# A change to a kernel

A Trainium2 kernel in raw Bass for eight cores. Each change is traced through the code before it is run; then its result is given, and at the end why.

## The inputs

From the reference program:

~~~python
D_MODEL = 1024
BATCH = 4
SEQ = 4096
DEPTH = 4
DEC_BATCH = 8
DEC_SEQ = 32
PAST_LEN = 2048
CHUNK = 64
N_MIXERS = 4
EXPAND = 2
D_INNER = EXPAND * D_MODEL
MLP_BLOCK = 128
MLP_GROUPS = 8
MLP_GROUP_W = D_INNER // MLP_GROUPS
SCONV_W = 3
CCONV_W = 31
POOL_WINDOWS = (2, 4, 8, 16)
POOL_GROUPS = len(POOL_WINDOWS)
POOL_GROUP_W = D_INNER // POOL_GROUPS
POOL_HIST = max(POOL_WINDOWS) - 1
EPS = 1e-6
kernel_name = "hybrid_streaming_encoder_step"
def setup_inputs(seed: int = 0) -> dict:
    key = jax.random.key(seed)
    ks = jax.random.split(key, 32)
    f32 = jnp.float32
    D, E = D_MODEL, D_INNER
    def nrm(k, shape, scale=1.0):
        return jax.random.normal(k, shape, f32) * scale
    return {
        "x_prompt": nrm(ks[0], (BATCH, SEQ, D)),
        "x_sample": nrm(ks[1], (DEC_BATCH, DEC_SEQ, D)),
        "state_conv_b": nrm(ks[2], (DEC_BATCH, SCONV_W - 1, E)),
        "state_conv_c": nrm(ks[3], (DEC_BATCH, CCONV_W - 1, E), 0.5),
        "state_pool_d": nrm(ks[4], (DEC_BATCH, POOL_HIST, E)),
        "c_prompt": nrm(ks[5], (BATCH, D)),
        "c_sample": nrm(ks[6], (DEC_BATCH, D)),
        "w_ada": nrm(ks[7], (DEPTH, D, 3 * D), 0.5 * D ** -0.5),
        "b_ada": nrm(ks[8], (DEPTH, 3 * D), 0.02),
        "g_norm": 1.0 + nrm(ks[9], (DEPTH, D), 0.02),
        "w_in_a": nrm(ks[10], (D, 3 * E), D ** -0.5),
        "ln_a_g": 1.0 + nrm(ks[11], (E,), 0.02),
        "ln_a_b": nrm(ks[12], (E,), 0.02),
        "w_s_a": nrm(ks[13], (MLP_GROUPS, MLP_BLOCK, MLP_BLOCK), MLP_BLOCK ** -0.5),
        "b_s_a": 1.0 + nrm(ks[14], (MLP_GROUPS, MLP_BLOCK), 0.02),
        "w_out_a": nrm(ks[15], (E, D), E ** -0.5),
        "w_in_b": nrm(ks[16], (D, 4 * E), D ** -0.5),
        "w_conv_b": nrm(ks[17], (SCONV_W, E), SCONV_W ** -0.5),
        "w_out_b": nrm(ks[18], (E, D), E ** -0.5),
        "w_in_c": nrm(ks[19], (D, 3 * E), D ** -0.5),
        "w_conv_c": nrm(ks[20], (CCONV_W, E), CCONV_W ** -0.5),
        "b_conv_c": nrm(ks[21], (E,), 0.02),
        "ln_c_g": 1.0 + nrm(ks[22], (E,), 0.02),
        "ln_c_b": nrm(ks[23], (E,), 0.02),
        "w_out_c": nrm(ks[24], (E, D), E ** -0.5),
        "w_in_d": nrm(ks[25], (D, 2 * E), D ** -0.5),
        "w_pool_d": nrm(ks[26], (POOL_GROUPS, POOL_GROUP_W, POOL_GROUP_W), POOL_GROUP_W ** -0.5),
        "scale_pool_d": 1.0 + nrm(ks[27], (E,), 0.1),
        "w_out_d": nrm(ks[28], (E, D), E ** -0.5),
        "g_final": 1.0 + nrm(ks[29], (D,), 0.02),
    }
~~~

## The kernel

This version passes the check below. Parts that the changes do not touch are left out, as marked.

~~~python
import numpy as np
import concourse.bass as bass
import concourse.mybir as mybir
from concourse.bass_utils import run_bass_kernel_spmd
F32 = mybir.dt.float32
BF16 = mybir.dt.bfloat16
ALU = mybir.AluOpType
AF = mybir.ActivationFunctionType
AX = mybir.AxisListType.X
XY = mybir.AxisListType.XY
D = 1024
E = 2048
EPS = 1e-6
HALO = 50
# ... lines 15 to 29 stand in the diff
CST = [("c", 16), ("gn", 32), ("bada", 96), ("gf", 8), ("maskc", 1), ("invc", 64), ("prm", 128), ("st", 16 * 47)]
CST_OFF = {}
_o = 0
for _n, _w in CST:
    CST_OFF[_n] = (_o, _w)
    _o += _w
CST_W = _o
CST_HEAD = 16 + 32 + 96
def span(g, late):
    o = LATE if g == 0 and late else 0
    return HOFF[g] + o, NCOL[g] - o
def v3(v, a):
    return v.rearrange("p (a b) -> p a b", a=a)
def eorder(l):
    return [e for e in range(16) if e not in LAST[l]] + list(LAST[l])
class Signal:
    def __init__(self, nc, name, known):
        self.sem = nc.alloc_semaphore(name)
        self.n = 0
        self.at = {}
        self.known = known.get(name, {})
    def tick(self, *key, by=1):
        self.n += by
        self.at[key] = self.n
        return by
    def __getitem__(self, key):
        return self.known.get(key if isinstance(key, tuple) else (key,), 1)
class Pair:
    def __init__(self, known):
        self.turn = 0
        self.slot = {}
        self.out = {}
        self.held = {}
        self.known = known
    def take(self, key):
        self.turn ^= 1
        self.slot[key] = self.turn
        before = self.held.get(self.turn)
        self.held[self.turn] = key
        return self.turn, before
    def of(self, key):
        return self.known["slot"].get(key, 0)
# ... lines 72 to 76 left out
        self.sem = [nc.alloc_semaphore("ring_%d" % i) for i in range(NSLOT)]
# ... lines 78 to 88 left out
        free, place, count, after, k = list(range(NSLOT)), {}, [0] * NSLOT, {}, 0
# ... lines 90 to 112 left out
def build_program(known):
# ... lines 114 to 195 left out
    tmp = sb("tmp", TMPW)
# ... lines 197 to 211 left out
        i = ring.slot(spec)
        return ringT[:, i * 2048:(i + 1) * 2048]
    def whole(g, sl, late=False):
        return PSB[:, 3 * sl:3 * sl + 3, 0:span(g, late)[1] // 3]
    def pieces(g, sl, late=False):
        W = span(g, late)[1] // 3
        if g == 0:
            return [(PSB[:, 3 * sl:3 * sl + 3, 0:W], 0, span(0, late)[1], 3, 0)]
        t = NPA - 2 * W
        return [(PSB[:, 3 * sl:3 * sl + 2, 0:W], 0, 2 * W, 2, 0),
                (PSB[:, 3 * sl + 2, 0:t], 2 * W, t, 1, 0),
                (PSB[:, 3 * sl + 2, t:t + 32], NPA, 32, 1, 1)]
    def shp(ap, nb):
        return v3(ap, nb) if nb > 1 else ap
    def norm_of(l, g):
        gn, ln = (1, l) if g == 0 else (0, l + 1)
        return gn, ln, 1 if l == 2 else 0
    def norm_span(g, l):
        c0 = 0 if (l == 0 and g == 0) else span(g, l > 2)[0]
        n = XCOL[g] - c0
        return c0, n, n // 3
    def apply_plan(lag):
        return {4: (0, 1, 2), 5: (3, 4), 6: (5, 6), 7: (7,)} if lag else {3: (0,), 4: (1, 2), 5: (3, 4), 6: (5, 6), 7: (7,)}
    RB, QD = 0, 1152
    SCR = {0: 2560, 1: 6528, 3: 8000}
    GV, VN, JK, GBC, WR, LB, RBB, RBS, BBS = 0, 3072, 4096, 4608, 7680, 8192, 8448, 9472, 2048
    W32 = v3(tf(6656, 1024), 8)
    rs_f, rss_f = tf(VN, 1024), tf(JK, 256)
    biasL, biasR, biasRS = tb(LB, 512), tb(RBB, 2048), tb(RBS, 512)
    vn = tb(VN, 2048)
    wr = v3(tb(WR, 1024), 8)
    gbc = tf(GBC, 2048)
    outb = outP[2].rearrange("p a b -> p (a b)").bitcast(BF16)
    gvs, vns, wrs = wrep.bitcast(F32), outb[:, 0:512], v3(outb[:, 512:576], 2)
    w32s = v3(histG.rearrange("p a b -> p (a b)").bitcast(F32)[:, 0:64], 2)
    SO = 24
    fx = stat[:, 0:16]
    wrepT = v3(wrep, 16)
    def blocks0(g):
        if g == 0:
            return [(0, 0, HALO, XTRA)] + [(128 + 128 * i, HALO + 128 * i, 128, 0) for i in range(8)]
        return [(128 * i, 128 * i, 128, 0) for i in range(8)]
    def gvh(bi, hf):
        return tf(GV + ((2 * bi + hf) % 3) * 1024, 1024)
    def zt0(g, c):
        t = [0, 576, 1152, 1728] if g == 0 else [6656, RBB, RBB + 544]
        return tb(t[c % len(t)], NCOL[g]), len(t)
    def cut1(c):
        base = (c % 2) * 3264
        return base, base + 1088, base + 2176
    SIG, GB, RBUF, WD, SQ, YB = 0, (1088, 1664), (2240, 4480), (6720, 7232), 7744, (8320, 8896)
    ZS = [576 * i for i in range(6)]
    MEAN, RST, TT, FM, FV = 4544, 5632, (3456, 6720, 7808), 8896, 9280
    def geo2(g):
        NI = NCOL[g]
        NC = span(g, True)[1]
        WB = NC if g == 0 else NC + 30
        return NI, NC, NI - NC, NC // 2, WB // 2, WB // 2 + 12
    def even_odd(G, a, n, nb=1):
        return v3(G, 2)[:, :, a // 2:(a + n) // 2].rearrange("p r (b m) -> p b r m", b=nb)
    def pairs(ap, nb=1):
        if nb > 1 and len(ap.shape) == 3:
            return ap.rearrange("p b (m r) -> p b r m", r=2)
        return ap.rearrange("p (b m r) -> p b r m", b=nb, r=2)
    def conv_parts(WC):
        n1 = 352
        n2 = WC - n1
        return [(0, 0, 0, n1, 0), (0, 1, 0, n2, n1), (1, 2, 0, n1, 0), (1, 1, n2, n2, n1)]
    def conv_taps(ci):
        return tb(WD[ci], 1024)
    FOLDS = ((3, 2), (1, 0))
    def fold_specs(q):
        return [("pool", q), ("wT", 2 * q), ("wT", 2 * q + 1)], [("fold", 2 * q), ("fold", 2 * q + 1)]
    PV, SM, DL, PD, H3 = (0, 1152, 2304), (3456, 4608), (5760, 6848), 16, 15
    CORDER3 = [c for gq in (3, 2, 1, 0) for c in range(4 * gq, 4 * gq + 4)]
    pooled = tf(8512, 512)
    WL = NCOL[1] // 3
    QL = WL // 4
    sd_l, bd_l, mk_l = tf(1600, QL), tf(1728, WL), tf(2112, 4)
    def sq_l(d):
        return tb(2176 + 192 * d, WL)
    def tensor(h):
        bank = {}
        def weights(spec):
            ring.ask(spec)
            h.wait_ge(ring.sem[ring.slot(spec)], ring.landed(spec))
            return ring_ap(spec)
        def slot(key):
            sl, before = ps.take(key)
            if before is not None:
                h.wait_ge(*ps.emptied(before, signals))
            return sl
# ... lines 304 to 313 left out
        def inproj(key, g, w, ci, late=False):
            sl = slot(key)
            pr, W = in_pairs(g, w, ci, late)
            steps(sl, W, pr).then_inc(pe.sem, pe.tick(*key))
        def inproj_pair(l, keys, g, ws, late=False):
            sls, before = zip(*[ps.take(k) for k in keys])
            for lo, hi in ((0, HEAD_K), (HEAD_K, 8)):
# ... lines 321 to 379 left out
        def phase0(g):
            for it in range(8):
                spec = ("in0", it, g)
                if it == 0:
                    inproj_pair(0, [("u", g, 0), ("u", g, 1)], g, [(spec, 0), (spec, 1)])
                else:
                    w = v3(weights(spec), 8)
                    for ci in range(2):
                        inproj(("u", g, 2 * it + ci), g, w, ci)
                ring.drop(spec, pe.n)
                ada_hook(0, g, it)
# ... lines 391 to 394 left out
            nb = len(blocks)
            first_bank = notes["first_bank"][g] = 0 if ps.turn == 1 else 4
            def front(bi, nqs):
                hc = blocks[bi][0]
                b0 = first_bank if bi == 0 else 0
                for nq in nqs:
# ... lines 401 to 408 left out
                    for kh in range(2):
# ... lines 410 to 414 left out
                        if bi == nb - 1:
# ... lines 416 to 423 left out
            def back(bi):
# ... lines 425 to 429 left out
                else:
                    h.wait_ge(dve.sem, dve["mix", g, bi - 1, 3])
                if g == 1 and bi == 3:
                    h.wait_ge(dve.sem, dve["s8"])
                if g == 1 and bi == 4:
                    h.wait_ge(dve.sem, dve["mix", 1, "s", 3])
                mix_bias(bi, no, w0, biasR)
                for bk_ in range(4):
                    if bk_ % 2 == 0:
                        h.wait_ge(dve.sem, dve["vn", g, bi, bk_ // 2])
                    if bk_ == 0:
                        h.wait_ge(act.sem, act["wr", g, bi])
                    pv = v3(PSB[:, 4 + bk_, :], 4)
                    for i in range(4):
                        cc = bk_ * 4 + i
                        ins = h.matmul(pv[:, i, 0:no], lhsT=vn[0:128, cc * 128:(cc + 1) * 128], rhs=wr[0:128, cc // 2, w0:w0 + no],
                                       start=False, stop=True, skip_group_check=True)
                    ins.then_inc(pe.sem, pe.tick("mix", g, bi, bk_))
            def sample_front():
                h.wait_ge(act.sem, act["vg", 1, 2, 1])
                for kc in range(8):
                    for nq in range(4):
                        ins = h.matmul(PSB[32 * nq:32 * nq + 32, 2, :], lhsT=hT[:, kc, NPA:NPA + 32], rhs=v3(ring_ap(vspec[nq * 2 + kc // 4]), 4)[:, kc % 4, :],
                                       start=(kc == 0), stop=(kc == 7), skip_group_check=True)
                ins.then_inc(pe.sem, pe.tick("sv"))
            def sample_stats():
                h.wait_ge(dve.sem, dve["mix", 1, 2, 3])
                h.wait_ge(act.sem, act["ssq"])
                h.matmul(PSB[:, 7, 0:2], lhsT=qsum, rhs=stat[:, SO:SO + 2], start=True, stop=True).then_inc(pe.sem, pe.tick("sst"))
            def sample_back():
                h.wait_ge(dve.sem, dve["mix", 1, 3, 3])
                mix_bias("s", 32, 0, biasRS)
                h.wait_ge(dve.sem, dve["vns", 3])
                h.wait_ge(act.sem, act["wrs"])
                for i in range(4):
                    for bk_ in range(4):
                        r = 32 * bk_
                        ins = h.matmul(v3(PSB[:, 4 + bk_, :], 4)[:, i, 0:32], lhsT=vns[r:r + 32, i * 128:(i + 1) * 128], rhs=wrs[r:r + 32, i // 2, :],
                                       start=False, stop=True, skip_group_check=True)
                ins.then_inc(pe.sem, pe.tick("mix", 1, "s", 3))
            for bi in range(nb):
                front(bi, (0, 1))
                if g == 1 and bi == 4:
                    sample_stats()
                if g == 1 and bi == 5:
                    sample_back()
                front(bi, (2, 3))
                if bi:
                    back(bi - 1)
                if g == 1 and bi == 2:
                    sample_front()
            ada_hook(0, g, 8)
            ps.turn = 1
            ps.held = {}
            h.wait_ge(act.sem, act["vg", g, nb - 1, 1])
            for it in range(8):
# ... lines 486 to 495 stand in the diff
                ada_hook(0, g, 9 + it)
        def phase1(g):
            for it in range(8):
                specs = [("in1", b * 8 + it, g) for b in (1, 2, 3, 0)]
                for sp in specs:
                    ring.ask(sp)
                if it == 0:
                    inproj_pair(1, [("cg", g, 0), ("hv", g, 0)], g, [(specs[0], 0), (specs[1], 0)])
                for ci in range(2):
                    c = 2 * it + ci
                    for j, nm in enumerate(("cg", "hv", "z1", "bg")):
                        if c or j > 1:
                            w = weights(specs[j]) if ci == 0 else ring_ap(specs[j])
                            inproj((nm, g, c), g, v3(w, 8), ci)
                for sp, nm in zip(specs, ("cg", "hv", "z1", "bg")):
                    ring.drop(sp, pe.at[nm, g, 2 * it + 1])
                ada_hook(1, g, it)
        def fold(q, k):
            wspec, ospec = fold_specs(q)
            if k == 0:
                for sp in wspec:
                    weights(sp)
                for sp in ospec:
                    ring.ask(sp)
            wp = v3(ring_ap(wspec[0]), 4)
            sl = slot(("fold", q, k))
            for u in range(2):
                d = 2 * k + u
                for cc in range(4):
                    ins = h.matmul(PSB[:, 3 * sl + u, :], lhsT=v3(ring_ap(wspec[1 + cc // 2]), 2)[:, cc % 2, d * 128:(d + 1) * 128], rhs=wp[:, cc, :],
                                   start=(cc == 0), stop=(cc == 3))
            if k == 0:
                for fi in range(4):
                    for cc in range(4):
                        ins = h.matmul(PSB[:, 3 * sl + 2, 16 * fi:16 * fi + 15], lhsT=wp[:, cc, fi * 128:(fi + 1) * 128], rhs=hist3[:, 4 * q + cc, :],
                                       start=(cc == 0), stop=(cc == 3))
            ins.then_inc(pe.sem, pe.tick("fold", q, k))
            if k == 3:
                for sp in wspec + ospec:
                    ring.drop(sp, pe.n)
        def phase2(g):
            NI, NC, CO, HC, WC, RW = geo2(g)
# ... lines 538 to 552 left out
            def sums(c):
                h.wait_ge(act.sem, act["sq2", g, c])
                for src, b in ((ysT[:, c, 0:NC], 6), (tb(SQ, NC), 7)):
                    for q in range(3):
                        ins = h.matmul(PSB[32 * q:32 * q + 32, b, 0:W], lhsT=onesE, rhs=src[:, q * W:(q + 1) * W],
                                       start=(c == 0), stop=(c == 15), skip_group_check=True)
                ins.then_inc(pe.sem, pe.tick("sum2", g, c))
            def ztile(c):
                spec = ("in2", 16 + c // 2, g)
                w = v3(weights(spec) if c % 2 == 0 else ring_ap(spec), 8)
                inproj(("z2", g, c), g, w, c % 2, late=True)
                if c % 2:
                    ring.drop(spec, pe.n)
            def bcast(nm, src_o, sig, val):
                sl = slot((nm, g))
                h.wait_ge(sig.sem, val)
                for q in range(3):
                    ins = h.matmul(PSB[:, 3 * sl + q, 0:W], lhsT=sel[32 * q:32 * q + 32, :], rhs=tf(src_o, W)[32 * q:32 * q + 32, :],
                                   start=True, stop=True)
                ins.then_inc(pe.sem, pe.tick(nm, g))
            for i in range(16):
                specs = [("in2", i // 2, g), ("in2", 8 + i // 2, g)]
                for sp in specs:
                    ring.ask(sp)
                if i == 0:
                    inproj_pair(2, [("ag", g, 0), ("a", g, 0)], g, [(specs[1], 0), (specs[0], 0)])
                else:
                    for nm, sp in (("ag", specs[1]), ("a", specs[0])):
                        w = weights(sp) if i % 2 == 0 else ring_ap(sp)
                        inproj((nm, g, i), g, v3(w, 8), i % 2)
                if i % 2 == 1:
                    for sp, nm in zip(specs, ("a", "ag")):
                        ring.drop(sp, pe.at[nm, g, i])
                    ada_hook(2, g, i // 2)
                if i >= 2:
                    conv(i - 2)
                if i >= 5:
                    sums(i - 5)
            qa, qb = FOLDS[g]
            conv(14)
            ztile(0)
            sums(11)
# ... lines 595 to 603 stand in the diff
            ztile(2)
            sums(15)
            ztile(3)
            bcast("mean", FM, dve, dve["mean", g])
            ztile(4)
            fold(qb, 0)
            bcast("rstd", FV, act, act["root2", g])
            ztile(5)
            for c in range(2, 16):
                if c + 4 < 16:
                    ztile(c + 4)
                    ada_hook(2, g, c + 4)
                    if c + 4 in (7, 9, 11):
                        fold(qb, (c - 1) // 2)
        def phase3(g):
            for j, c in enumerate(CORDER3):
                specs = [("wpv", c // 2, g), ("in3", 8 + c // 2, g)]
                for sp in specs:
                    ring.ask(sp)
                if j == 0:
                    inproj_pair(3, [("pv", g, c), ("z3", g, c)], g, [(sp, c % 2) for sp in specs], True)
                else:
                    for nm, sp in (("pv", specs[0]), ("z3", specs[1])):
                        w = weights(sp) if j % 2 == 0 else ring_ap(sp)
                        inproj((nm, g, c), g, v3(w, 8), c % 2, late=True)
                if j % 2 == 1:
                    for sp, nm in zip(specs, ("pv", "z3")):
                        ring.drop(sp, pe.at[nm, g, c])
                    ada_hook(3, g, j // 2)
                    if g == 1 and j // 2 in (2, 4):
                        pooled_rows(j // 2 // 2 - 1)
        def pooled_rows(p):
            specs = [("in3", 4 * p + q) for q in range(4)]
            ws = [v3(weights(sp), 8) for sp in specs]
            h.wait_ge(dve.sem, dve["tail"])
            for kc in range(8):
                for q in range(4):
                    ins = h.matmul(PSB[32 * q:32 * q + 32, 6 + p, 0:256], lhsT=sc32[:, kc, :], rhs=ws[q][:, kc, :],
                                   start=(kc == 0), stop=(kc == 7), skip_group_check=True)
            ins.then_inc(pe.sem, pe.tick("rows", p))
            for sp in specs:
                ring.drop(sp, pe.n)
        def out_phase(l, g):
# ... lines 647 to 655 left out
            for lo, hi in zip(CUTS[l], CUTS[l][1:]):
# ... lines 657 to 752 left out
    def scalar(h):
# ... lines 754 to 759 left out
            q96 = tf(QD, norm_span(g, l)[2])[0:96, :]
            h.wait_ge(dve.sem, dve["rec", g, l])
            h.activation(out=q96, in_=q96, func=AF.Sqrt).then_inc(act.sem, act.tick("root", g, l))
        def bc_out(g, l):
            _, n, W = norm_span(g, l)
            sl = ps.of(("nbc", g, l))
            h.wait_ge(pe.sem, pe["nbc", g, l])
            h.activation(out=v3(tf(RB, n), 3), in_=PSB[:, 3 * sl:3 * sl + 3, 0:W], func=AF.Copy).then_inc(act.sem, act.tick("bc", g, l))
            ps.out[("nbc", g, l)] = ("act", act.n)
        def ada_out(l, part, scr):
            h.wait_ge(pe.sem, pe["ada", l, part])
            h.activation(out=tf(scr, 256), in_=PSB[:, 6, 0:256], func=AF.Copy).then_inc(act.sem, act.tick("ada", l, part))
        def ada_hook(l, g, i):
            tab = ADA.get((l, g), {})
            if i in tab:
                ada_out(*tab[i], SCR[l])
        def phase0(g):
            for c in range(16):
                sl = ps.of(("u", g, c))
                h.wait_ge(pe.sem, pe["u", g, c])
                h.activation(out=v3(ysT[:, c, 0:NCOL[g]], 3), in_=whole(g, sl), func=AF.Gelu).then_inc(act.sem, act.tick("u", g, c))
                ps.out[("u", g, c)] = ("act", act.n)
                if c % 2:
                    ada_hook(0, g, c // 2)
            nb = len(blocks0(g))
            first_bank = known["first_bank"].get(g, 0)
            def front(bi):
                so = (bi % 2) * 10
                b0 = first_bank if bi == 0 else 0
                for hf in range(2):
                    gv = gvh(bi, hf)
                    if g == 0 and bi == 0 and hf == 0:
                        h.wait_ge(dve.sem, dve["biasL"])
                    if 2 * bi + hf >= 3:
                        h.wait_ge(dve.sem, dve[("vn", g) + divmod(2 * bi + hf - 3, 2)])
                    h.wait_ge(pe.sem, pe["v", g, bi, 2 * hf + 1, 1])
                    if hf:
                        h.wait_ge(act.sem, act.n)
                    h.activation(out=gv, in_=PS[:, b0 * 512 + hf * 1024:b0 * 512 + (hf + 1) * 1024], func=AF.Gelu,
                                 accum_out=stat[:, so + hf:so + hf + 1]).then_inc(act.sem, act.tick("vg", g, bi, hf))
                    if g == 0 and bi == 0 and hf == 0:
                        h.wait_ge(dve.sem, dve["lo", "s"])
# ... lines 802 to 807 stand in the diff
                    h.wait_ge(pe.sem, pe["mix", g, bi - 1, 3])
                h.activation(out=wr, in_=W32, func=AF.Copy, scale=stat[:, (bi % 2) * 10 + 6:(bi % 2) * 10 + 7]).then_inc(act.sem, act.tick("wr", g, bi))
            def sample_front():
                h.wait_ge(pe.sem, pe["sv"])
                h.activation(out=gvs, in_=PSB[:, 2, :], func=AF.Gelu, accum_out=stat[:, SO:SO + 1]).then_inc(act.sem, act.tick("sg"))
                h.wait_ge(act.sem, act.n)
                h.activation(out=tb(JK, 512), in_=gvs, func=AF.Square, accum_out=stat[:, SO + 1:SO + 2]).then_inc(act.sem, act.tick("ssq"))
            def sample_scale():
                h.wait_ge(landing("wss"), 64)
                h.wait_ge(pool.sem, pool["rsS"])
                h.activation(out=wrs, in_=w32s, func=AF.Copy, scale=stat[:, SO + 6:SO + 7]).then_inc(act.sem, act.tick("wrs"))
# ... lines 819 to 830 stand in the diff
            for c in range(16):
                z, nz = zt0(g, c)
# ... lines 833 to 843 stand in the diff
            NC = NCOL[g]
            for c in range(16):
                CG = cut1(c)[0]
                sl = ps.of(("cg", g, c))
                if c >= 2:
                    h.wait_ge(dve.sem, dve["ys", 1, g, c - 2])
                h.wait_ge(pe.sem, pe["cg", g, c])
                h.activation(out=v3(tf(CG, NC), 3), in_=whole(g, sl), func=AF.Copy).then_inc(act.sem, act.tick("cg", g, c))
                ps.out[("cg", g, c)] = ("act", act.n)
                sl = ps.of(("z1", g, c))
                h.wait_ge(pe.sem, pe["z1", g, c])
                h.activation(out=v3(ysT[:, c, 0:NC], 3), in_=whole(g, sl), func=AF.Silu).then_inc(act.sem, act.tick("z1", g, c))
                ps.out[("z1", g, c)] = ("act", act.n)
                if c % 2:
                    ada_hook(1, g, c // 2)
        def phase2(g):
            NI, NC, CO, HC, WC, RW = geo2(g)
            W = NC // 3
            def sigmoid(c):
                sl = ps.of(("ag", g, c))
                if c:
                    h.wait_ge(dve.sem, dve["glu" if g else "gl", g, c - 1])
                h.wait_ge(pe.sem, pe["ag", g, c])
                h.activation(out=v3(tf(SIG, NI), 3), in_=whole(g, sl), func=AF.Sigmoid).then_inc(act.sem, act.tick("sig", g, c))
                ps.out[("ag", g, c)] = ("act", act.n)
            def square2(c):
                ci = c % 2
                h.wait_ge(landing("back%d" % ci), 32 * (8 * g + c // 2 + 1))
                if c:
                    h.wait_ge(pe.sem, pe["sum2", g, c - 1])
                h.activation(out=tb(SQ, NC), in_=ysT[:, c, 0:NC], func=AF.Square).then_inc(act.sem, act.tick("sq2", g, c))
            def conv_out(c):
                ci = c % 2
                sl = ps.of(("cv", g, c))
                Y = v3(tb(YB[ci], 2 * HC), 2)
                if 8 * g + c // 2:
                    h.wait_ge(landing("back%d" % ci), 32 * (8 * g + c // 2))
                h.wait_ge(pe.sem, pe["cv", g, c])
                for hf, bk_, at, n, m0 in conv_parts(WC):
                    segs = [(0, n, m0)] if g == 0 or m0 == 0 else [(0, NPA // 2 - m0, m0), (n - 16, 16, NPA // 2)]
                    for o, k, d in segs:
                        h.activation(out=Y[:, hf, d:d + k], in_=PSB[:, 3 * sl + bk_, at + o:at + o + k], func=AF.Identity,
                                     bias=prmT[:, c, (3, 7)[hf]:(3, 7)[hf] + 1]).then_inc(act.sem, act.tick("cv", g, c))
                ps.out[("cv", g, c)] = ("act", act.n)
            def z_out(c):
                sl = ps.of(("z2", g, c))
                if c >= 6:
                    h.wait_ge(dve.sem, dve["ys", 2, g, c - 6])
                h.wait_ge(pe.sem, pe["z2", g, c])
                h.activation(out=v3(tb(ZS[c % 6], NC), 3), in_=whole(g, sl, True), func=AF.Silu).then_inc(act.sem, act.tick("z2", g, c))
                ps.out[("z2", g, c)] = ("act", act.n)
            def bc2(nm, dst):
                sl = ps.of((nm, g))
                h.wait_ge(pe.sem, pe[nm, g])
                h.activation(out=v3(tf(dst, NC), 3), in_=PSB[:, 3 * sl:3 * sl + 3, 0:W], func=AF.Copy).then_inc(act.sem, act.tick(nm, g))
                ps.out[(nm, g)] = ("act", act.n)
            def norm_silu(c):
                t = tf(TT[c % 3], NC)
                h.wait_ge(dve.sem, dve["n2", g, c])
                h.activation(out=ysT[:, c, 0:NC].rearrange("p (m r) -> p r m", r=2), in_=v3(t, 2), func=AF.Silu,
                             scale=prmT[:, c, 4:5], bias=prmT[:, c, 5:6]).then_inc(act.sem, act.tick("n2", g, c))
            def fold_out(q, k):
                sl = ps.of(("fold", q, k))
                h.wait_ge(pe.sem, pe["fold", q, k])
                for hf in range(2):
                    o = v3(ring_ap(("fold", 2 * q + hf)), 8)[:, 2 * k:2 * k + 2, :]
                    h.activation(out=o, in_=PSB[:, 3 * sl:3 * sl + 2, 256 * hf:256 * hf + 256], func=AF.Copy).then_inc(act.sem, act.tick("fold", q, k, hf))
                ps.out[("fold", q, k)] = ("act", act.n)
            for i in range(16):
                sigmoid(i)
                if i % 2:
                    ada_hook(2, g, i // 2)
                if i >= 5:
                    square2(i - 5)
                if i >= 2:
                    conv_out(i - 2)
            qa, qb = FOLDS[g]
            conv_out(14)
# ... lines 922 to 933 stand in the diff
            h.activation(out=tf(FV, W)[0:96, :], in_=tf(FV, W)[0:96, :], func=AF.Sqrt).then_inc(act.sem, act.tick("root2", g))
            warm(AF.Silu, ("z2", g))
            z_out(4)
            bc2("rstd", RST)
            norm_silu(0)
            z_out(5)
            norm_silu(1)
            for c in range(2, 16):
                if c + 4 < 16:
                    z_out(c + 4)
                    ada_hook(2, g, c + 4)
                    if c + 4 in (7, 9, 11):
                        fold_out(qb, (c - 1) // 2)
                norm_silu(c)
        def phase3(g):
            NC = span(g, True)[1]
            wd = H3 + (NC if g == 0 else NC + H3)
            for j, c in enumerate(CORDER3):
                pv = tf(PV[j % 3], PD + wd)[:, PD:PD + wd]
                if j < 3:
                    h.wait_ge(dve.sem, dve["pad", g, j])
                else:
                    h.wait_ge(dve.sem, dve["dl", g, j - 3])
                if g == 1:
                    h.activation(out=pv[:, 0:H3], in_=outP[3][:, c, :], func=AF.Copy).then_inc(act.sem, act.tick("hist", c))
                    h.activation(out=pv[:, H3 + NPA:2 * H3 + NPA], in_=stT[:, c, HS[3]:HS[3] + H3], func=AF.Copy).then_inc(act.sem, act.tick("hist", c, 1))
                sl = ps.of(("pv", g, c))
                h.wait_ge(pe.sem, pe["pv", g, c])
                for src, cc, n, nb, smp in pieces(g, sl, True):
                    h.activation(out=shp(pv[:, H3 + cc + smp * H3:H3 + cc + smp * H3 + n], nb), in_=src, func=AF.Copy).then_inc(act.sem, act.tick("pv", g, c))
                ps.out[("pv", g, c)] = ("act", act.n)
                sl = ps.of(("z3", g, c))
                h.wait_ge(pe.sem, pe["z3", g, c])
                h.activation(out=v3(ysT[:, c, 0:NC], 3), in_=whole(g, sl, True), func=AF.Silu).then_inc(act.sem, act.tick("ys3z", g, c))
                ps.out[("z3", g, c)] = ("act", act.n)
                if j % 2:
                    ada_hook(3, g, j // 2)
                    if g == 1 and j // 2 in (2, 4):
                        p = j // 2 // 2 - 1
                        h.wait_ge(pe.sem, pe["rows", p])
                        h.activation(out=pooled[:, 256 * p:256 * p + 256], in_=PSB[:, 6 + p, 0:256], func=AF.Copy).then_inc(act.sem, act.tick("rows", p))
        def out_phase(l, g):
# ... lines 976 to 1028 left out
    def vector(h):
# ... lines 1030 to 1119 left out
        def phase0(g):
            blocks = blocks0(g)
            nb = len(blocks)
            for it in range(8):
                if g == 0 and it == 0:
                    mix_bias()
                ada_hook(0, g, it)
            def row_stats(bi):
# ... lines 1128 to 1138 left out
                for hf in range(2):
                    h.scalar_tensor_tensor(out=vn[:, hf * 1024:(hf + 1) * 1024], in0=gvh(bi, hf), scalar=st(3), in1=gbc[:, hf * 1024:(hf + 1) * 1024],
                                           op0=ALU.subtract, op1=ALU.mult).then_inc(dve.sem, dve.tick("vn", g, bi, hf))
            def gate_u(key, oc, no):
                for bk_ in range(4):
                    y = ysT[:, 4 * bk_:4 * bk_ + 4, oc:oc + no]
                    h.wait_ge(pe.sem, pe["mix", g, key, bk_] if key != "s" else pe["mix", 1, "s", 3])
                    h.tensor_tensor(out=y, in0=v3(PSB[:, 4 + bk_, :], 4)[:, :, 0:no], in1=y, op=ALU.mult).then_inc(dve.sem, dve.tick("mix", g, key, bk_))
            def back(bi):
                gate_u(bi, blocks[bi][1], blocks[bi][2])
            def sample_stats():
                st = lambda i: stat[:, SO + i:SO + i + 1]
                h.wait_ge(pe.sem, pe["sst"])
                h.tensor_scalar(out=st(3), in0=PSB[:, 7, 0:1], scalar1=1.0 / E, scalar2=None, op0=ALU.mult).then_inc(dve.sem, dve.tick("s3"))
                h.tensor_scalar(out=st(8), in0=PSB[:, 7, 1:2], scalar1=1.0 / E, scalar2=EPS, op0=ALU.mult, op1=ALU.add).then_inc(dve.sem, dve.tick("s8"))
                h.wait_ge(dve.sem, dve["s3"])
                h.tensor_scalar(out=st(4), in0=st(3), scalar1=st(3), scalar2=None, op0=ALU.mult).then_inc(dve.sem, dve.tick("s4"))
                h.wait_ge(dve.sem, dve.n)
                h.tensor_scalar(out=st(5), in0=st(8), scalar1=st(4), scalar2=None, op0=ALU.subtract).then_inc(dve.sem, dve.tick("s5"))
                for q in range(4):
                    r = slice(32 * q, 32 * q + 32)
                    h.scalar_tensor_tensor(out=vns[r, :], in0=gvs[r, :], scalar=stat[r, SO + 3:SO + 4], in1=gbc[r, 512 * q:512 * q + 512],
                                           op0=ALU.subtract, op1=ALU.mult).then_inc(dve.sem, dve.tick("vns", q))
            def vrows_work():
                h.wait_ge(pool.sem, pool["rsS"])
                h.tensor_scalar(out=gvs, in0=gvs, scalar1=stat[:, SO + 3:SO + 4], scalar2=stat[:, SO + 6:SO + 7],
                                op0=ALU.subtract, op1=ALU.mult).then_inc(dve.sem, dve.tick("vr0"))
                for q in range(4):
                    r = slice(32 * q, 32 * q + 32)
                    h.wait_ge(dve.sem, dve.n)
                    h.tensor_tensor(out=gvs[r, :], in0=gvs[r, :], in1=gbc[r, 512 * q:512 * q + 512], op=ALU.mult).then_inc(dve.sem, dve.tick("vr1", q))
                h.wait_ge(landing("lnb"), 64)
                h.wait_ge(dve.sem, dve.n)
                h.tensor_tensor(out=gvs, in0=gvs, in1=tf(BBS, 512), op=ALU.add).then_inc(dve.sem, dve.tick("vrows"))
            for bi in range(nb):
                if g == 1 and bi == 4:
                    sample_stats()
                if g == 1 and bi == 5:
                    gate_u("s", NPA, 32)
                if bi == nb - 1:
                    row_stats(bi - 1)
                if bi:
                    back(bi - 1)
                if bi != nb - 2:
                    row_stats(bi)
# ... lines 1184 to 1194 stand in the diff
                    vrows_work()
                if c % 2:
                    ada_hook(0, g, 9 + c // 2)
        def phase1(g):
            NC = NCOL[g]
            H = 2
            wd = NC if g == 0 else NC + H
            for c in range(16):
                CG, P, AC = cut1(c)
                p, a = tf(P, 1088), tf(AC, 1088)
                if g == 0:
                    h.memset(p[:, 0:H], 0.0).then_inc(dve.sem, dve.tick("p0", g, c))
                else:
                    h.tensor_copy(out=p[:, 0:H], in_=outP[1][:, c, :]).then_inc(dve.sem, dve.tick("ph", g, c))
                    h.tensor_copy(out=p[:, H + NPA:2 * H + NPA], in_=stT[:, c, 0:H]).then_inc(dve.sem, dve.tick("p0", g, c))
                sl = ps.of(("hv", g, c))
                h.wait_ge(act.sem, act["cg", g, c])
                h.wait_ge(pe.sem, pe["hv", g, c])
                for src, cc, n, nb, smp in pieces(g, sl):
                    h.tensor_tensor(out=shp(p[:, H + cc + smp * H:H + cc + smp * H + n], nb), in0=shp(tf(CG + cc, n), nb), in1=src,
                                    op=ALU.mult).then_inc(dve.sem, dve.tick("hv", g, c))
                ps.out[("hv", g, c)] = ("dve", dve.n)
                if g == 0:
                    if c == 0:
                        h.wait_ge(landing("cst1"), 16)
                    h.wait_ge(dve.sem, dve.n)
                    h.tensor_scalar_mul(out=p[:, HALO:HALO + H], in0=p[:, HALO:HALO + H], scalar1=maskc[:, 0:1]).then_inc(dve.sem, dve.tick("pm", g, c))
                    h.wait_ge(dve.sem, dve.n)
                    h.tensor_copy(out=outP[1][:, c, :], in_=p[:, NC:NC + H]).then_inc(dve.sem, dve.tick("pt", g, c))
                else:
                    h.wait_ge(dve.sem, dve.n)
                    h.tensor_copy(out=outP[1][:, c, :], in_=p[:, NPA:NPA + H]).then_inc(dve.sem, dve.tick("cb_p", c))
                    h.tensor_copy(out=outS[1][:, c, :], in_=p[:, NC + H:NC + 2 * H]).then_inc(dve.sem, dve.tick("cb_s", c))
                h.tensor_scalar_mul(out=a[:, 0:wd], in0=p[:, 2:2 + wd], scalar1=prmT[:, c, 2:3]).then_inc(dve.sem, dve.tick("t2", g, c))
                for k in (1, 0):
                    h.wait_ge(dve.sem, dve.n)
                    h.scalar_tensor_tensor(out=a[:, 0:wd], in0=p[:, k:k + wd], scalar=prmT[:, c, k:k + 1], in1=a[:, 0:wd],
                                           op0=ALU.mult, op1=ALU.add).then_inc(dve.sem, dve.tick("tap", g, c, k))
                sl = ps.of(("bg", g, c))
                h.wait_ge(pe.sem, pe["bg", g, c])
                h.wait_ge(dve.sem, dve.n)
                for src, cc, n, nb, smp in pieces(g, sl):
                    h.tensor_tensor(out=shp(tf(CG + cc, n), nb), in0=shp(a[:, cc + smp * H:cc + smp * H + n], nb), in1=src,
# ... lines 1238 to 1244 left out
        def phase2(g):
# ... lines 1246 to 1252 left out
            def glu(c):
# ... lines 1254 to 1267 left out
                for src, cc, n, nb, smp in pieces(g, sl):
                    h.tensor_tensor(out=even_odd(G, H + cc + smp * H, n, nb), in0=pairs(tf(SIG + cc, n), nb), in1=pairs(src, nb),
# ... lines 1270 to 1359 left out
        def phase3(g):
            NC = span(g, True)[1]
            HL = HALO - LATE
# ... lines 1363 to 1510 left out
    def gpsimd(h):
# ... lines 1512 to 1526 left out
        def phase0(g):
            for it in range(8):
                refill(("in0", it, g))
                ada_hook(0, g, it)
            nb = len(blocks0(g))
# ... lines 1532 to 1535 left out
            for bi in range(nb):
# ... lines 1537 to 1539 left out
                if bi == nb - 1:
# ... lines 1541 to 1545 left out
                if bi != nb - 2:
                    rsqrt(bi)
            for it in range(8):
                refill(("in0", 16 + it, g))
                ada_hook(0, g, 9 + it)
        def phase1(g):
            for it in range(8):
                for b in (1, 2, 3, 0):
                    refill(("in1", b * 8 + it, g))
                if g == 0 and it == 0:
                    h.wait_ge(landing("vrows"), 64)
                    h.dma_start(out=wrep, in_=wrep_d).then_inc(landing("wrep"), 16)
                ada_hook(1, g, it)
# ... lines 1559 to 1569 left out
        def phase2(g):
            NI, NC, CO, HC, WC, RW = geo2(g)
            def ztile(c):
                if c % 2:
                    refill(("in2", 16 + c // 2, g))
# ... lines 1575 to 1591 left out
            ztile(0)
            ztile(1)
            fold_end(qa)
            for c in range(2, 6):
                ztile(c)
            for c in range(2, 16):
                if c + 4 < 16:
                    ztile(c + 4)
# ... lines 1600 to 1625 left out
    def sync(h):
        def phase0(g):
# ... lines 1628 to 1640 left out
            else:
                h.wait_ge(dve.sem, dve["vn", 1, 7, 1])
# ... lines 1643 to 1803 left out
~~~

## The check

Each version is built for the chip and then run in the instruction-level simulator with its race detector on. The run must end, and the outputs must be finite and agree with the reference within bounds. A version can fail by a data race, a semaphore race, a deadlock, NaN or inf, wrong values, a read of memory that it has not written, or a refusal by the build. The simulator fills memory that was never written with NaN and refuses most reads of bytes that still belong to an earlier tile. The race detector takes semaphore waits and drains, with what follows from them, as order. Queue order serves between TensorE's matmuls and transposes, except in the row-tile case below; on another engine it does not order a compute instruction's write after an earlier compute instruction's read, whatever the distance. It also counts as data races, when nothing orders them, two engines on one PSUM bank and 32-partition quadrant, reads included; two matmuls from different row tiles of one tiling mode into one bank and quadrant; and two Pool instructions in which different Q7 cores both read or both write the same 16 partitions, the cores being counted from each operand's start partition. A wait on an engine's compute instruction covers its earlier compute instructions. Most reads of SBUF or PSUM bytes last written under another tensor's name are refused, padding included.

## Change 1, to the kernel above

~~~diff
--- before.py
+++ after.py
@@ -15,15 +15,15 @@
 XTRA = 128 - HALO
 NPA = 1024
 NCOL = (HALO + NPA, NPA + 32)
-LATE = 18
+LATE = 30
 HOFF = (XTRA, 0)
 XCOL = (XTRA + NCOL[0], NCOL[1])
-HEAD_K = 6
+HEAD_K = 4
 NSLOT = 8
 GW = 1120
 HIST = {1: 2, 2: 30, 3: 15}
 HS = {1: 0, 2: 2, 3: 32}
-CUTS = {0: (0, 12, 16), 1: (0, 12, 16), 2: (0, 8, 11, 13, 16), 3: (0, 12, 16)}
+CUTS = {0: (0, 10, 16), 1: (0, 10, 16), 2: (0, 8, 11, 13, 16), 3: (0, 10, 16)}
 LAST = {0: (12, 13, 14, 15), 1: (12, 13, 14, 15), 2: (12, 13, 14, 15), 3: (0, 1, 2, 3)}
 ADA = {(0, 0): {12: (0, 2)}, (0, 1): {1: (1, 0), 3: (1, 1)}, (1, 0): {1: (1, 2), 3: (2, 2), 5: (2, 0)},
        (1, 1): {1: (2, 1), 3: (3, 0), 5: (3, 1)}, (3, 0): {3: (3, 2)}}
@@ -486,10 +486,14 @@
                 spec = ("in0", 16 + it, g)
                 w = v3(weights(spec), 8)
                 for ci in range(2):
-                    if it == 1 and ci == 0:
+                    c = 2 * it + ci
+                    if c == 1:
+                        h.wait_ge(dve.sem, dve["mix", g, nb - 2, 1])
+                    if c == 4:
                         h.wait_ge(dve.sem, dve["mix", g, nb - 1, 1])
-                    inproj(("z0", g, 2 * it + ci), g, w, ci)
-                    if it + ci == 0:
+                    inproj(("z0", g, c), g, w, ci)
+                    if c == 2:
+                        h.wait_ge(act.sem, act["z0", g, 1])
                         back(nb - 1)
                         ps.turn = 1
                 ring.drop(spec, pe.n)
@@ -595,9 +599,9 @@
             fold(qa, 0)
             sums(12)
             fold(qa, 1)
+            ztile(1)
             conv(15)
             fold(qa, 2)
-            ztile(1)
             sums(13)
             fold(qa, 3)
             sums(14)
@@ -802,6 +806,8 @@
                     h.wait_ge(act.sem, act.n)
                     h.activation(out=tb(JK, 1024), in_=gv, func=AF.Square,
                                  accum_out=stat[:, so + 2 + hf * 6:so + 3 + hf * 6]).then_inc(act.sem, act.tick("vsq", g, bi, hf))
+                    if bi == nb - 1 and hf == 0:
+                        scale_w(bi - 1)
             def scale_w(bi):
                 h.wait_ge(pool.sem, pool["rs", g, bi])
                 if bi:
@@ -819,12 +825,10 @@
             for bi in range(nb):
                 if g == 1 and bi == 4:
                     sample_scale()
-                if bi == nb - 1:
-                    scale_w(bi - 1)
                 front(bi)
                 if g == 1 and bi == 2:
                     sample_front()
-                if bi != nb - 2:
+                if bi < nb - 2:
                     scale_w(bi)
                 if bi == nb - 1:
                     warm(AF.Silu, ("z0", g))
@@ -833,11 +837,11 @@
                 sl = ps.of(("z0", g, c))
                 if c >= nz:
                     h.wait_ge(dve.sem, dve["ys", 0, g, c - nz])
-                if c == 0:
-                    h.wait_ge(act.sem, act["wr", g, nb - 1])
                 h.wait_ge(pe.sem, pe["z0", g, c])
                 h.activation(out=v3(z, 3), in_=whole(g, sl), func=AF.Silu).then_inc(act.sem, act.tick("z0", g, c))
                 ps.out[("z0", g, c)] = ("act", act.n)
+                if c == 0:
+                    scale_w(nb - 1)
                 if c % 2:
                     ada_hook(0, g, 9 + c // 2)
         def phase1(g):
@@ -922,12 +926,12 @@
             square2(11)
             z_out(0)
             square2(12)
+            square2(13)
+            z_out(1)
             conv_out(15)
-            z_out(1)
-            square2(13)
             square2(14)
+            square2(15)
             z_out(2)
-            square2(15)
             z_out(3)
             bc2("mean", MEAN)
             h.wait_ge(dve.sem, dve["var", g])
@@ -1184,11 +1188,11 @@
             ada_hook(0, g, 8)
             for c in range(16):
                 z, _ = zt0(g, c)
-                if c == 1:
-                    h.wait_ge(dve.sem, dve["mix", g, nb - 1, 0])
+                if c == 3:
+                    h.wait_ge(dve.sem, dve["mix", g, nb - 1, 3])
                 h.wait_ge(act.sem, act["z0", g, c])
                 h.tensor_tensor(out=ysT[:, c, 0:NCOL[g]], in0=ysT[:, c, 0:NCOL[g]], in1=z, op=ALU.mult).then_inc(dve.sem, dve.tick("ys", 0, g, c))
-                if c == 0:
+                if c == 2:
                     h.wait_ge(dve.sem, dve.n)
                     back(nb - 1)
                 if g == 1 and c == 4:
~~~

### Trace

1. Hunks in order.
   - `LATE` goes 18 to 30, narrowing the late spans of group 0.
   - `HEAD_K` goes 6 to 4, the K split of `inproj_pair`.
   - `CUTS` goes 12 to 10 for layers 0, 1 and 3.
   - TensorE `phase0`: `back(nb - 1)` moves from after z0 tile 0 to after tile 2, with new waits at c = 1, 2 and 4 (banks 0-7).
   - TensorE `phase2`: `ztile(1)` moves ahead of `conv(15)`.
   - ScalarE `phase0`: `scale_w(nb - 2)` moves inside `front(nb - 1)`, and `scale_w(nb - 1)` moves behind the z0 activation of c = 0. Buffers are `wr`, `W32` and `tmp`.
   - ScalarE `phase2`: `z_out(1)` and `square2(13)` move ahead of `conv_out(15)`, and `square2(15)` moves ahead of `z_out(2)`.
   - VectorE `phase0`: the last `back` moves from c == 0 to c == 2.

2. `LATE`. `span(0, True)` is (78 + 30, 1044), and 1044 / 3 = 348 divides evenly. `geo2(0)` gives NC = 1044, CO = 30, HC = WC = 522 and RW = 534. CO/2 + RW = 15 + 534 = 549, and the old 9 + 540 is also 549, so the read end does not move. `conv_parts(522)` gives n2 = 170, filling bank columns 0-170 and 170-340. Does the halo still suffice? Pooling at column 50 needs columns from 35; layer 2 there needs inputs from 5; layer 1 spoils only 0 and 1. Column 30 is early enough, so the span closes.

3. `HEAD_K` and `CUTS`. The pair loop covers (0,4) and (4,8), all of K once. `CUTS` of (0,10,16) still covers 16 chunks, and layer 2 already uses odd cuts. The bodies are left out; the printed lines show no fault.

4. TensorE z0 slots. `ps.turn = 1`, so c = 0 takes slot 0 (banks 0-2), c = 1 slot 1 (banks 3-5), c = 2 slot 0. Then `ps.turn = 1` makes c = 3 slot 0 and c = 4 slot 1. Are banks 4 and 5 free for c = 1? `dve["mix", g, nb - 2, 1]` covers the reads of both. For `back(nb - 1)`, `act["z0", g, 1]` empties banks 3-5, and its own wait on `mix` of nb - 2, index 3, frees 6 and 7. c = 4 waits for mix index 1 of nb - 1. The z0 and mix uses of these banks are ordered.

5. Deadlock question for `wr`. `back(nb - 1)` needs `act["wr", g, nb - 1]`, issued after z0 tile 0, which needs only `pe["z0", g, 0]`. `scale_w(nb - 1)` needs `mix` of nb - 2, already issued on TensorE. `scale_w(nb - 2)` inside the last front needs `rs` of nb - 2 and `mix` of nb - 3, both from earlier work. No cycle appears.

6. VectorE order. ys 0, 1, 2 are followed by a wait on `dve.n`, the last mix multiplies, and at c == 3 a wait on mix index 3. Both updates are products on `ysT`, so order does not alter the value. Does any reader take ys 0 early? TensorE reaches c = 15 only after tile 13 is emptied, which needed ys 9, later than the mix. This closes.

7. What shares `tmp` with the z0 tiles? In group 0, `zt0` gives word offsets [0, 576, 1152, 1728], each 1074 bf16, that is 537 words. `gvh` uses words 0-3071 in three slots of 1024. nb = 9; block 8 uses (16 % 3) = slot 1, words 1024-2047, and (17 % 3) = slot 2. Block 7 hf 1 uses slot 0.

8. Tile 0, words 0-536, overlaps slot 0, read by `vn` (7, 1). TensorE waited for `dve["vn", g, 7, 1]` inside `back(7)` before z0 tile 0, and ScalarE waits for `pe["z0", g, 0]`. Ordered.

9. Tile 1, words 576-1112, overlaps slot 1 at 1024-1112, and tile 2, words 1152-1688, lies inside it. The reader is the VectorE `scalar_tensor_tensor` with `in0=gvh(bi, hf)` for `vn` (8, 0). Before the change TensorE issued tile 1 after `back(8)`, whose waits on `vn` (8, 0) and (8, 1) passed through `pe["z0", g, 1]` to ScalarE. Now `back(8)` follows tile 2. What remains for ScalarE's tile 1: `pe["z0", g, 1]`, which carries only mix (7, 1); `pool["rs", g, 8]` and `pe["mix", g, 7, 3]` from `scale_w(8)`; and no `ys` wait, since c < 4. Printed, none covers `vn` (8, 0). The rsqrt body is left out; the analogous sample code computes its variance before its `vns`, so `rs` gives no printed reason to imply `vn`.

10. Group 1 uses t = [6656, 8448, 8992], each 528 words. `W32 = v3(tf(6656, 1024), 8)` occupies words 6656-7679. The new sequence on ScalarE is: Silu writes words 6656-7183 for c = 0, then `scale_w(7)` runs `h.activation(out=wr, in_=W32, ...)`. The old order put `scale_w(7)` first and kept `h.wait_ge(act.sem, act["wr", g, nb - 1])` before the overwrite; both are gone. Block 7's `wr` for half the `W32` words is therefore built from gate values.

11. Is that write-then-read at least ordered? Between the two stand only waits on `pool` `rs` (1, 7) and `pe` mix (1, 6, 3). Neither follows from z0 tile 0 completing. The Trainium skill's VectorE page says the pipeline does not make a same-engine read-after-write safe without a semaphore, and it names a ScalarE accumulator case read stale. So this pair is an unordered access as well as a wrong operand, and it rests on printed lines only.

12. Also in group 1, tile 1 at word 8448 overwrites `biasR = tb(RBB, 2048)`, words 8448-9471, before `back(7)` calls `mix_bias(bi, no, w0, biasR)`. TensorE waits for `act["z0", g, 1]` first, so that access is ordered, but the bias is finite gate data: wrong values.

13. Remaining places. ScalarE stat columns for `scale_w(nb - 2)` have the parity opposite to `front(nb - 1)`, so no clash. In `phase2`, ScalarE order z 0, z 1, `cv` 15, z 2 matches the TensorE order ztile 0, 1, conv 15, 2; `conv` and the fold bodies are partly left out. The ada matmul at index 12 writes bank 6 after c = 7, where only ys 1 is implied and no longer mix (8, 2); its own waits are left out.

14. Ranking. The group 0 overlap of tiles 1 and 2 with `vn` (8, 0) comes earliest and is a race unless an unseen pool wait covers it. The group 1 write and read of `W32` with no completion wait is a race on every schedule. The corrupted `wr` and `biasR` would give wrong finite values even without a detector. With the detector on, a data race should be reported first, with wrong values as the next likeliest result.

Verdict before the run: it fails with a data race (chance of passing: 4 in 100).

### Result

The version failed with a data race.

~~~text
RaceCondition: Single-core race (core 0)
WRITE(tmp) without proper synchronization with prior op READ(tmp) which is DVE instruction #165, but this WRITE is only synchronized with DVE instructions through #164.
Prior Instruction I-19111 : DVE TensorScalarPtr out=[dt.bfloat16@tmp_set+6144:[[19712, 128], [1, 1024]]] in=[dt.float32@tmp_set+1024:[[9856, 128], [1, 1024]], dt.float32@stat_set+3:[[36, 128], [1, 1]], dt.float32@tmp_set+4608:[[9856, 128], [1, 1024]]] op0=AluOpType.subtract reverse0=False op1=AluOpType.mult reverse1=False apply_transpose=False is_tensor_scalar_addr=False is_scalar_tensor_tensor=True is_tensor_tensor_scan=False negate_second_output=False  update:S[dve]++1
Current Instruction I-17411 : ACT Activation out=[dt.bfloat16@tmp_set+1152:[[19712, 128], [1, 1074]]] in=[dt.float32@ps_set+1536:[[4096, 128], [512, 3], [1, 358]], 0, 1, 0] func=ActivationFunctionType.Silu  update:S[act]++1
~~~

## Trying a fix

Step 9 found this fault: the ACT write at bf16 offset 1152 is z0 tile 1 at word 576, and the DVE read at float32 offset 1024 is `vn` (8, 0). A repair can supply a ScalarE wait on that read; steps 10, 12 and 13 name three related hazards, mended too.

~~~diff
--- before.py
+++ after.py
@@ -255,5 +255,5 @@
         return tf(GV + ((2 * bi + hf) % 3) * 1024, 1024)
     def zt0(g, c):
-        t = [0, 576, 1152, 1728] if g == 0 else [6656, RBB, RBB + 544]
+        t = [0, 576, 1152, 1728] if g == 0 else [1520, 992, 464]
         return tb(t[c % len(t)], NCOL[g]), len(t)
     def cut1(c):
@@ -498,4 +498,6 @@
                         ps.turn = 1
                 ring.drop(spec, pe.n)
+                if it == 3:
+                    h.wait_ge(dve.sem, dve["mix", g, nb - 1, 3])
                 ada_hook(0, g, 9 + it)
         def phase1(g):
@@ -838,4 +840,6 @@
                 if c >= nz:
                     h.wait_ge(dve.sem, dve["ys", 0, g, c - nz])
+                if c == 1:
+                    h.wait_ge(dve.sem, dve["vn", g, nb - 1, 1])
                 h.wait_ge(pe.sem, pe["z0", g, c])
                 h.activation(out=v3(z, 3), in_=whole(g, sl), func=AF.Silu).then_inc(act.sem, act.tick("z0", g, c))
~~~

The wait on `vn` (nb - 1, 1) covers tiles 1 and 2 in both groups. Group 1 tiles now fill words 464 to 2047: tile 0 lies in the gate slot already freed by block 6, and `W32`, `biasR` and the words from `BBS` stay whole. The wait at it == 3 protects bank 6. VectorE issues all awaited work without needing these steps, so no cycle appears. The risk is an unseen user of the low words or a hidden fault elsewhere. Chance of passing: 70 in 100.

The patched version passed the check.

The run confirms that the race is gone and nothing else fails; the patched version was not run on a chip. The moved `back(nb - 1)` stays, but ScalarE's tile 1 now waits for the last `vn`. "VectorE issues all awaited work without needing these steps" is false for the mix wait: mix (nb - 1, 3) follows `ys` 2, so it needs z0 tile 2. No cycle results. The wait at it == 3 rests on left-out ada lines and no run tested it alone.

## Why change 1 failed

The rule, from the check, is that a write over a buffer must be ordered after the earlier reads of it on another engine, by a wait or a drain or by what follows from one, and a wait on an engine's compute instruction covers its earlier compute instructions. Before the change, the `vn` waits inside `back(8)` reached ScalarE through `pe["z0", g, 1]`. The change issues `back(8)` after tile 2, so that semaphore no longer carries them.

The Trainium skill's architecture page calls unsynchronized concurrent access a real hazard, so results on a chip can be wrong too: VectorE may read Silu output in place of Gelu values.

The trace in hindsight. Step 9 decided it, and its doubt about the left-out pool code is settled: no pool wait covered that read.

Steps 10 to 12 named group 1's `W32` and `biasR` overwrites (not run). The patched version has neither, since `[1520, 992, 464]` moves those tiles. Step 12 did not mention tile 2, words 8992-9519, whose Silu can run beside `back(7)` reading `biasR` (not run).

Step 6's "order does not alter the value" holds only up to rounding between the products.

Step 13's "only ys 1 is implied" is false: TensorE's wait at c == 4 implies mix (8, 1), and so ys 2. Bank 6 is read by mix (8, 2), which that wait does not cover, so the doubt stands. Step 13's bank 6 doubt rests partly on left-out ada lines; the patched version's wait on mix index 3 at it == 3, ahead of the ada matmul, covers it. Whether it would have failed was not run.

To carry over. When a block of matmuls is issued later, list the waits inside it that other engines inherited through the next tile's semaphore, and check every buffer those engines overwrite earlier than before.
